# A change to a kernel

A Trainium2 kernel in raw Bass. Each change is traced through the code before it is run; then its result is given, and at the end why.

## The inputs

From the reference program:

~~~python
D_MODEL = 1024
BATCH = 1
SEQ = 512
DEPTH = 2
DEC_BATCH = 1
DEC_SEQ = 32
PAST_LEN = 128
CHUNK = 64
N_PAIRS = DEPTH // 2
EPS = 1e-6
NEG_INF = -1e30
ROPE_THETA = 500000.0
HEAD_DIM = 64
ROT_DIM = HEAD_DIM // 4
Q_BLOCK = 128
POOL_WINDOWS = (2, 4, 8, 16)
POOL_GROUP = D_MODEL // 8
D_A = len(POOL_WINDOWS) * POOL_GROUP
POOL_STATE = max(POOL_WINDOWS) - 1
H_B = D_MODEL // 128
HKV_B = 2
GQA_B = H_B // HKV_B
WINDOW = 128
WIN_CHUNKS = WINDOW // CHUNK
D_B = H_B * HEAD_DIM
D_EVEN_IN = D_A + D_B + 2 * HKV_B * HEAD_DIM
H_C = 4
DK_C = 64
DV_C = 128
GATE_RANK = 16
GATE_NORM = 16.0
D_CQK = H_C * DK_C
D_C = H_C * DV_C
H_D = 4
HD_D = 64
D_D = H_D * 2 * HD_D
D_ODD_IN = 2 * D_CQK + 2 * D_C + GATE_RANK + 3 * D_D
D_FF = 2816
CONV_W = 3
kernel_name = 'hybrid_streaming_encoder_step'
_drawn_inputs = setup_inputs
def setup_inputs(seed: int = 0) -> dict:
    key = jax.random.key(seed)
    ks = iter(list(jax.random.split(key, 32)))
    def nrm(shape, scale):
        return scale * jax.random.normal(next(ks), shape, jnp.float32)
    def gain(shape):
        return 1.0 + 0.05 * jax.random.normal(next(ks), shape, jnp.float32)
    swa_rows = min(WINDOW, PAST_LEN)
    return {
        'x_prompt': nrm((BATCH, SEQ, D_MODEL), 1.0),
        'x_sample': nrm((DEC_BATCH, DEC_SEQ, D_MODEL), 1.0),
        'cache_pool': nrm((N_PAIRS, DEC_BATCH, POOL_STATE, D_A), 1.0),
        'cache_swa_k': nrm((N_PAIRS, DEC_BATCH, swa_rows, HKV_B, HEAD_DIM), 1.0),
        'cache_swa_v': nrm((N_PAIRS, DEC_BATCH, swa_rows, HKV_B, HEAD_DIM), 1.0),
        'state_gla': nrm((N_PAIRS, DEC_BATCH, H_C, DK_C, DV_C), 0.5),
        'cache_diff_k': nrm((N_PAIRS, DEC_BATCH, PAST_LEN, H_D, 2, HD_D), 1.0),
        'cache_diff_v': nrm((N_PAIRS, DEC_BATCH, PAST_LEN, H_D, 2 * HD_D), 1.0),
        'cache_ffn_conv': nrm((DEPTH, DEC_BATCH, CONV_W - 1, D_FF), 1.0),
        'norm_mix_w': gain((DEPTH, D_MODEL)),
        'norm_ffn_w': gain((DEPTH, D_MODEL)),
        'final_norm_w': gain((D_MODEL,)),
        'even_w_in': nrm((N_PAIRS, D_MODEL, D_EVEN_IN), D_MODEL ** -0.5),
        'pool_w': nrm((N_PAIRS, len(POOL_WINDOWS), POOL_GROUP, POOL_GROUP), POOL_GROUP ** -0.5),
        'pool_scale': gain((N_PAIRS, D_A)),
        'swa_sinks': nrm((N_PAIRS, H_B), 1.0),
        'even_w_out': nrm((N_PAIRS, D_A + D_B, D_MODEL), (D_A + D_B) ** -0.5),
        'odd_w_in': nrm((N_PAIRS, D_MODEL, D_ODD_IN), D_MODEL ** -0.5),
        'gla_w_gate2': nrm((N_PAIRS, GATE_RANK, D_CQK), GATE_RANK ** -0.5),
        'gla_b_gate': nrm((N_PAIRS, D_CQK), 0.1),
        'gla_norm_w': gain((N_PAIRS, DV_C)),
        'diff_lambda': nrm((N_PAIRS, 4, HD_D), 0.1),
        'diff_norm_w': gain((N_PAIRS, 2 * HD_D)),
        'odd_w_out': nrm((N_PAIRS, D_C + D_D, D_MODEL), (D_C + D_D) ** -0.5),
        'ffn_w_up': nrm((DEPTH, D_MODEL, 2 * D_FF), D_MODEL ** -0.5),
        'ffn_conv_w': nrm((DEPTH, CONV_W, D_FF), 0.5),
        'ffn_conv_b': nrm((DEPTH, D_FF), 0.02),
        'ffn_w_down': nrm((DEPTH, D_FF, D_MODEL), D_FF ** -0.5),
    }
def setup_inputs(seed=0):
    import zlib
    import numpy as np
    out = dict(_drawn_inputs(seed))
    spreads = {}
    factors = {'swa_sinks': 8.0, 'gla_norm_w': 3.62, 'diff_norm_w': 3.914, 'ffn_conv_b': 3.719}
    for name, (base, spread) in spreads.items():
        noise = np.random.default_rng([zlib.crc32(name.encode()), seed]).standard_normal(out[name].shape)
        drawn = base * np.exp(spread * noise) if base else spread * noise
        out[name] = jnp.asarray(drawn.astype(out[name].dtype))
    for name, factor in factors.items():
        out[name] = (out[name] * factor).astype(out[name].dtype)
    return out
~~~

## The kernel

This version passes the check below. Parts that the changes do not touch are left out, as marked.

~~~python
import math
from contextlib import ExitStack
import concourse.bass as bass
import numpy as np
from concourse import mybir
F32 = mybir.dt.float32
F32R = mybir.dt.float32r
BF16 = mybir.dt.bfloat16
ALU = mybir.AluOpType
ACT = mybir.ActivationFunctionType
AX = mybir.AxisListType
P = 128
D, SEQ, SMP, PAST = 1024, 512, 32, 128
T = SEQ + SMP
HALF = T // 2
ONE, TWO = 304, 240
KC = D // P
FF = 2816
FC = FF // P
CHUNK = 64
EPS = 1e-6
NEG = -1e30
LAMBDA_INIT = 0.8 - 0.6 * math.exp(-0.3 * 1)
POOL_W = (2, 4, 8, 16)
PS = 15
UE = PS + SEQ + PS + SMP
GE = 2 + SEQ + 2 + SMP
CO = SEQ + 2 + SMP
KEYS = SEQ + PAST + SMP
THETA, ROT = 500000.0, 16
EVEN_IN, ODD_IN, OUT, UP, DOWN_PARTS = 10, 25, 8, 2 * FC, 3
DOWN = KC * DOWN_PARTS
DOWN_ORDER = [(0, 0), (0, 1), (1, 0), (1, 1), (0, 2), (1, 2)]
S_EVEN_OUT = EVEN_IN
S_UP = [EVEN_IN + OUT, 0]
S_DOWN = [S_UP[0] + UP, 0]
S_ODD_IN = S_DOWN[0] + DOWN
S_ODD_OUT = S_ODD_IN + ODD_IN
S_UP[1] = S_ODD_OUT + OUT
S_DOWN[1] = S_UP[1] + UP
NSLAB = S_DOWN[1] + DOWN
RING, RAW = 4, 2
PIECE = 512
COLS = {}
_at = 0
for _name, _n in (("ident", 128), ("ones", 128), ("causal", 128), ("norm", 5 * KC), ("conv_w", 2 * FC * 3),
                  ("conv_b", 2 * FC), ("conv_past", 2 * FC * 2), ("pool_scale", 4), ("sinks", 8),
                  ("b_gate", 2), ("gla_norm", 1), ("diff_norm", 1), ("eps", 1), ("inv_count", 64)):
    COLS[_name] = (_at, _at + _n)
    _at += _n
NCONST = _at
ODD_CHUNKS = ["cr"] + ["cq"] * 2 + ["ck"] * 2 + ["cv"] * 4 + ["dv", "dk"] * 4 + ["dq"] * 4
ODD_PROJ = len(ODD_CHUNKS)
V_KW0, V_ALL = 4, 7
T_STATES = [2, 4, 6, 8, 9]
X_ODD = 3 * KC
NEVEN, NODD, NOUT = 5, 4, 23
PARTNER = [(k + 8) % 16 if k < 16 else k for k in range(32)]
EXP_LN_SET = 6
GLA_SLOT0 = 10
VECTOR_LAST, POOL_LAST = [0, 2, 4, 6, 7], [1, 3, 5]
TILES = [(t * P, P if t < 4 else SMP) for t in range(5)]
def build(nc, io):
    ctx = ExitStack()
    with ctx:
        base = 16512
        top = [base]
        def at(name, shape, dt, offset):
            return nc.alloc_sbuf_tensor_at(name, shape, dt, offset=offset)
        def sb(name, shape, dt=F32):
            size = int(np.prod(shape[1:])) * (2 if dt == BF16 else 4)
            size = (size + 31) // 32 * 32
            t = at(name, shape, dt, top[0])
            top[0] += size
            return t
        x = sb("x", [P, KC, T])
        h_at = top[0]
        h_both = sb("h_both", [P, 2, KC, T], F32R)
        h_lo_at = h_at + KC * T * 4
        h_hi, h_lo = h_both[:, 0], h_both[:, 1]
        y_at = top[0]
        y_both = sb("y_both", [P, 2, FC, T], F32R)
        y_lo_at = y_at + FC * T * 4
        y_hi, y_lo = y_both[:, 0], y_both[:, 1]
        w_hi = sb("w_hi", [P, RING, 1024], F32R)
        w_lo = sb("w_lo", [P, RING, 1024], F32R)
        w_raw = sb("w_raw", [P, RAW, 1024])
        sumsq = sb("sumsq", [P, T])
        rstd = sb("rstd", [P, T])
        sq_at = top[0]
        sq = sb("sq", [P, 2, T])
        ffn_at = top[0]
        gate = [sb(f"gate{p}", [P, GE]) for p in range(2)]
        conv = [sb(f"conv{p}", [P, CO]) for p in range(2)]
        consts = sb("consts", [P, NCONST])
        tails = sb("tails", [P, FC, 4])
        mask_q = sb("mask_q", [P, 2, P], BF16)
        mask_k = sb("mask_k", [P, CHUNK], BF16)
        small = sb("small", [P, 2, 24])
        elast = sb("elast", [P, 2, 9])
        lam = sb("lam", [P, 8])
        tick = sb("tick", [1, 1])
        dnorm = sb("dnorm", [P, 1])
        assert top[0] <= nc.sbuf_usable_end, (top[0], nc.sbuf_usable_end)
        def const(name, *shape):
            a, b = COLS[name]
            v = consts[:, a:b]
            if len(shape) == 2:
                v = v.rearrange("p (a b) -> p a b", a=shape[0])
            if len(shape) == 3:
                v = v.rearrange("p (a b c) -> p a b c", a=shape[0], b=shape[1])
            return v
        ident, ones, causal = const("ident"), const("ones"), const("causal")
        norm_w = const("norm", 5, KC)
        conv_w, conv_b, conv_past = const("conv_w", 2, FC, 3), const("conv_b", 2, FC), const("conv_past", 2, FC, 2)
        eps = const("eps")
        def region(prefix, start, end):
            here = [start]
            def take(name, shape):
                t = at(prefix + name, shape, F32, here[0])
                here[0] += (int(np.prod(shape[1:])) * 4 + 31) // 32 * 32
                assert here[0] <= end, name
                return t
            return take
# ... lines 125 to 136 left out
        e_diff = r2("diff", [P, 4, T])
        first_sq = at("first_squares", [P, KC, T], F32, y_lo_at + 12 * T * 4)
        def sums(n):
            return KC * n - (KC - 1) if n else 0
# ... lines 141 to 176 left out
        gate_rest, val_rest = sumsq[:, 0:TWO], sumsq[:, TWO:2 * TWO]
        o_s_in = sb("sample_state", [P, 256])
        o_s_out = o_wg
        psum = ctx.enter_context(nc.psum_tensor("psum", [P, 8, 512], F32))
        def pair(k):
            return psum[:, 2 * k:2 * k + 2, 0:HALF]
        def pieces(k):
            return [(psum[:, 2 * k, 0:HALF], 0, HALF),
                    (psum[:, 2 * k + 1, 0:SEQ - HALF], HALF, SEQ - HALF),
                    (psum[:, 2 * k + 1, SEQ - HALF:HALF], SEQ, SMP)]
        def halves(v):
            return v.rearrange("p (h t) -> p h t", h=2)
        def sem(name):
            return ctx.enter_context(nc.semaphore(name))
# ... lines 191 to 199 left out
        turned, side_mm = sem("turned"), sem("side_mm")
        s_ready, p_turned, o_ready = sem("s_ready"), sem("p_turned"), sem("o_ready")
        att_ready, og_ready = sem("att_ready"), sem("og_ready")
        head_sum = sem("head_sum")
        act, vec = sem("act"), sem("vec")
        sq_ready, rms_ready, h_hi_done = sem("sq_ready"), sem("rms_ready"), sem("h_hi_done")
        evac = sem("evac")
        silu_in, gated = sem("silu_in"), sem("gated")
        gla_hi, gla_lo = sem("gla_hi"), sem("gla_lo")
        v_out = sem("v_out")
        e_ready, pT_out, y_hi_done = sem("e_ready"), sem("pT_out"), sem("y_hi_done")
        gate_l, decays = sem("gate_l"), sem("decays")
        gelu_ready, ffn_hi = sem("gelu_ready"), sem("ffn_hi")
        gate_out, val_out = sem("gate_out"), sem("val_out")
        hsq_ready, hrms_ready = sem("hsq_ready"), sem("hrms_ready")
        setup = sem("setup")
        sum_add, h_ready = sem("sum_add"), sem("h_ready")
        x_upd, x_low = sem("x_upd"), sem("x_low")
        diff_ready = sem("diff_ready")
        y_lo_done = sem("y_lo_done")
        negm, p_norm = sem("negm"), sem("p_norm")
        gate_z, cum_ready, gla_in = sem("gate_z"), sem("cum_ready"), sem("gla_in")
        att_out, st_ready = sem("att_out"), sem("st_ready")
        head_out = sem("head_out")
        og_read, head_y = sem("og_read"), sem("head_y")
        gate_apart, val_apart = sem("gate_apart"), sem("val_apart")
        edge_in, tap_ready = sem("edge_in"), sem("tap_ready")
        conv_ready, y_f, y_ready = sem("conv_ready"), sem("y_f"), sem("y_ready")
        lam_sum, lam_exp = sem("lam_sum"), sem("lam_exp")
        in_cache = sem("in_cache")
        y_out, y_out_pool = sem("y_out"), sem("y_out_pool")
        last_rstd, x_weighed = sem("last_rstd"), sem("x_weighed")
        x_one, sq_one = sem("x_one"), sem("sq_one")
        EU = [(b, c) for b in range(5) for c in range(2)]
        OU = [(b, h) for b in range(5) for h in range(4)]
        EVEN_FILL = {0: 0, 1: 1, 2: 2, 4: 3, 6: 4, 8: 5, 9: 6}
        ODD_FILL = {-1: (0, 8), 0: (1, 2), 1: (1, 2), 2: (1, 1), 3: (1, 3), 4: (1, 3), 5: (1, 3), 6: (1, 3),
                    7: (1, 1), 8: (0, 1), 9: (0, 1)} | {u: (1, 1) for u in range(10, 20)}
        FILL_SIZE = [KC] * 4 + [4] * KC
        fill_at, fill_end, done, item = {}, {}, 0, 0
        for u in range(-1, 20):
            for place in range(2):
# ... lines 242 to 244 left out
                if done == FILL_SIZE[item]:
                    fill_end[u] = item
                    done, item = 0, item + 1
        assert done == 0 and item == 10
        def even_block(b):
            if b == 4:
                return (SEQ, SMP), (SEQ, PAST + SMP), [("cache", P), (4, SMP)]
            lo = max(b - 1, 0)
            return (b * P, P), (lo * P, (b + 1 - lo) * P), [(t, P) for t in range(lo, b + 1)]
        def odd_block(b):
            if b == 4:
                return (SEQ, SMP), (SEQ, PAST + SMP), [("cache", P), (4, SMP)]
            return (b * P, P), (0, (b + 1) * P), [(t, P) for t in range(b + 1)]
        def s_even(u):
            b = u % 2
            return psum[:, 2 * b:2 * b + 2, :].rearrange("p c (h k) -> p (c h) k", h=2)
        class Order:
            def __init__(self, eng, own):
                self.eng, self.own, self.n = eng, own, {}
                self.last = None
            def __call__(self, ins, sem_=None):
                s = self.own if sem_ is None else sem_
                ins.then_inc(s, 1)
                self.n[s.name] = self.n.get(s.name, 0) + 1
                self.last = (s, self.n[s.name])
                return self.n[s.name]
            def wait(self):
                self.eng.wait_ge(*self.last)
        def in_acc(first, n):
            return 1 if first and n == 2 else 2 + n % 2
        def settle(eng):
            eng.wait_ge(in_const, 16)
        block = ctx.enter_context(nc.Block())
        @block.sync
        def _(sp):
            def load(s, r):
                sp.dma_start(w_raw[:, r], io["weights"][s]).then_inc(in_w[r], 16)
            load(0, 0)
            for c in range(KC):
                sp.dma_start(x[:, c], io["x"][:, c]).then_inc(in_x[c], 16)
            load(1, 1)
            for s in range(RAW, RING):
                sp.wait_ge(w_ready, s - RAW + 1)
                load(s, s % RAW)
            with sp.Fori(1, NSLAB // RING) as i:
                for k in range(RING):
                    sp.wait_ge(w_ready, RING * i + (k - RAW + 1))
                    load(RING * i + k, k % RAW)
            for s in range(NSLAB // RING * RING, NSLAB):
                sp.wait_ge(w_ready, s - RAW + 1)
                load(s, s % RAW)
            for n in range(max(len(VECTOR_LAST), len(POOL_LAST))):
                for chunks, done in ((VECTOR_LAST, y_out), (POOL_LAST, y_out_pool)):
                    if n < len(chunks):
                        c = chunks[n]
                        sp.wait_ge(done, n + 1)
# ... lines 301 to 303 left out
        def _(pool):
# ... lines 305 to 323 left out
            for k in range(RING):
                if k == 2:
                    pool.wait_ge(h_ready, KC)
                split(0, k, first=True)
            first_odd = S_ODD_IN // RING
            with pool.Fori(1, first_odd + 1) as i:
# ... lines 330 to 346 left out
        def _(pe):
            def tiles(acc, s, pairs, first, last):
                for n, (kt, xh, xl) in enumerate(pairs):
                    wh = w_hi[:, s % RING, kt * P:(kt + 1) * P]
                    wl = w_lo[:, s % RING, kt * P:(kt + 1) * P]
                    for half in range(2):
                        cols = slice(half * HALF, (half + 1) * HALF)
                        out = psum[:, 2 * acc + half, 0:HALF]
                        pe.matmul(out, wh, xh[:, cols], start=first and n == 0, stop=False)
                        pe.matmul(out, wh, xl[:, cols], start=False, stop=False)
                        ins = pe.matmul(out, wl, xh[:, cols], start=False, stop=last and n == len(pairs) - 1)
                return ins
            def tiles_apart(acc, s, kt, both, first, last):
                wh = w_hi[:, s % RING, kt * P:(kt + 1) * P]
                wl = w_lo[:, s % RING, kt * P:(kt + 1) * P]
                one = psum[:, 2 * acc, 0:ONE]
                two = psum[:, 2 * acc + 1, 0:2 * TWO].rearrange("p (h t) -> p h t", h=2)
                pe.matmul(one, wh, both[:, 0, 0:ONE], start=first, stop=False)
                pe.matmul(one, wh, both[:, 1, 0:ONE], start=False, stop=False)
                pe.matmul(two, wh, both[:, :, ONE:T], start=first, stop=False)
                pe.matmul(one, wl, both[:, 0, 0:ONE], start=False, stop=last)
                return pe.matmul(two[:, 0], wl, both[:, 0, ONE:T], start=False, stop=last)
            def low_rank(acc, s, c):
                wh = w_hi[:, s % RING, c * P:c * P + 48]
                for half in range(2):
                    cols = slice(half * HALF, (half + 1) * HALF)
                    out = psum[0:48, 2 * acc + half, 0:HALF]
                    pe.matmul(out, wh, h_hi[:, c, cols], start=c == 0, stop=False)
                    ins = pe.matmul(out, wh, h_lo[:, c, cols], start=False, stop=c == KC - 1)
                return ins
            def h_tiles(c0, c1):
                return [(c, h_hi[:, c], h_lo[:, c]) for c in range(c0, c1)]
            def total(n, acc):
                pe.wait_ge(sum_add, sums(n + 1))
                for half in range(2):
                    ins = pe.matmul(psum[:, 2 * acc + half, 0:HALF], ones, sumsq[:, half * HALF:(half + 1) * HALF],
                                    start=True, stop=True)
                ins.then_inc(sum_ready, 1)
            def in_projection(n_norm, s0, ev0, chunks, side):
                for n in range(chunks):
                    pe.wait_ge(w_ready, s0 + n + 1)
                    if n >= (2 if n_norm else 3):
                        pe.wait_ge(evac, ev0 + n - 1)
                    ahead = 2 if n_norm and n == 1 else 0
                    if n_norm and n == 0:
                        pe.wait_ge(stacked, 1)
                    for c in range(ahead, KC):
                        if n_norm and n == 0 and c == KC - 2:
                            pe.wait_ge(w_ready, s0 + 2)
                            tiles(in_acc(False, 1), s0 + 1, h_tiles(0, 2), True, False)
                        if n == 0:
                            pe.wait_ge(h_ready, KC * n_norm + c + 1)
                        if n_norm and n == 0:
                            ins = low_rank(in_acc(False, n), s0 + n, c)
                        else:
                            ins = tiles(in_acc(n_norm == 0, n), s0 + n, h_tiles(c, c + 1), c == 0, c == KC - 1)
                        if n_norm == 0 and n == 2 and c == 1:
                            total(n_norm, 0)
                    ins.then_inc(slab_done, 1)
                    if n_norm and n == 0:
                        total(n_norm, 0)
                    side(n)
            def out_chunk(s, m, acc, yh, yl, c0):
                pe.wait_ge(w_ready, s + 1)
                part = [(4 * (m % 2) + c, yh[:, c0 + c], yl[:, c0 + c]) for c in range(4)]
                tiles(acc, s, part, True, True).then_inc(slab_done if m % 2 else mid_done, 1)
            def ffn(layer, n_norm, upd0):
                s0, d0, f0 = S_UP[layer], S_DOWN[layer], FC * layer
                def up(i, k, fresh=False):
                    pe.wait_ge(w_ready, RING * i + (s0 + k + 1))
                    if not fresh:
                        pe.wait_ge(val_out if k % 2 else gate_out, 2 * i + (f0 + k // 2 - 1))
                    for c in range(KC):
                        ins = tiles_apart(k, s0 + k, c, h_both[:, :, c], c == 0, c == KC - 1)
                    ins.then_inc(slab_done, 1)
# ... lines 422 to 428 left out
                total(n_norm, 3)
                up(0, 2, fresh=True)
                pe.wait_ge(rms_ready, n_norm + 1)
                up(0, 3, fresh=True)
                with pe.Fori(1, FC // 2) as i:
                    for k in range(RING):
                        up(i, k)
                def down(i, q):
                    for at_, (half, part) in enumerate(DOWN_ORDER):
                        j, k = 2 * q + half, 2 * DOWN_PARTS * q + at_
                        pe.wait_ge(w_ready, 4 * DOWN_PARTS * i + (d0 + k + 1))
                        lo, hi = 8 * part, min(8 * part + 8, FC)
                        if part == 0:
                            pe.wait_ge(x_upd, 4 * i + (upd0 + j - 1))
                            if j < 2:
                                pe.wait_ge(val_out, f0 + FC - 1)
                        for f in range(lo, hi):
                            if j == 0:
                                pe.wait_ge(y_ready, f0 + f + 1)
                            ins = tiles_apart(half, d0 + k, f - lo, y_both[:, :, f], f == 0, f == FC - 1)
                        ins.then_inc(slab_done, 1)
                with pe.Fori(0, 2) as i:
                    for q in range(2):
                        down(i, q)
            pe.wait_ge(in_const, 16)
            pe.wait_ge(setup, 1)
            def pool_product(g, acc):
                pe.wait_ge(diff_ready, g if g else 4)
                for half in range(2):
                    ins = pe.matmul(psum[:, 2 * acc + half, 0:HALF], e_wpool[:, g],
                                    e_diff[:, g, half * HALF:(half + 1) * HALF], start=True, stop=True)
                ins.then_inc(side_mm, 1)
            def even_side(n):
                if n == 4:
                    pe.wait_ge(evac, 4)
                    pe.wait_ge(rms_ready, 1)
                    for t, (c, w) in enumerate(TILES):
                        ins = pe.transpose(psum[0:w, t // 4, (t % 4) * P:(t % 4 + 1) * P], e_vT[:, c:c + w], ident)
                    ins.then_inc(turned, 1)
                if 6 <= n < 9:
                    g = n - 5
# ... lines 470 to 477 left out
            def even_scores(u):
# ... lines 479 to 485 left out
                S = s_even(u)
                for j in range(2):
                    for g in range(2):
                        rows = slice(64 * g, 64 * g + 64)
                        ins = pe.matmul(S[0:nq, 2 * g + j, 0:nk], e_qT[rows, 2 * c + j, q0:q0 + nq], e_kT[rows, k0:k0 + nk],
                                        start=True, stop=b == 4)
                        if b == 4 and j == 1:
                            ins.then_inc(s_ready, 1)
                    if b < 4:
                        for g in range(2):
                            rows = slice(64 * g, 64 * g + 64)
                            ins = pe.matmul(S[0:nq, 2 * g + j, nk - CHUNK:nk], mask_q[rows, 0], mask_k[rows],
                                            start=False, stop=b == 0)
                            if b > 0:
                                ins = pe.matmul(S[0:nq, 2 * g + j, 0:CHUNK], mask_q[rows, 1], mask_k[rows],
                                                start=False, stop=True)
                            if j == 1:
                                ins.then_inc(s_ready, 1)
            def even_values(u):
                b, c = EU[u]
                (_, nq), _, runs = even_block(b)
                pe.wait_ge(pT_out, u + 1)
                if c == 0 and b >= 2:
                    pe.wait_ge(y_lo_done, 4 + b - 1)
                for kb, (t, kn) in enumerate(runs):
# ... lines 511 to 516 left out
            def out_fill(s_out, m, upd0, ev):
                if m >= 1:
                    pe.wait_ge(x_upd, upd0 + m)
                elif s_out == S_EVEN_OUT:
                    pe.wait_ge(y_lo_done, 4)
                else:
                    pe.wait_ge(evac, ev)
                out_chunk(s_out + m // 2, m, 3, y_hi, y_lo, 0)
# ... lines 525 to 551 left out
            def turn(src, waits):
                for s, v in waits:
                    pe.wait_ge(s, v)
                for t, (c, w) in enumerate(TILES):
                    ins = pe.transpose(psum[0:w, t // 4, (t % 4) * P:(t % 4 + 1) * P], src[:, c:c + w], ident)
                ins.then_inc(turned, 1)
            def odd_side(n):
                if n == 1:
                    pe.wait_ge(in_odd, 16 * NODD)
                    pe.wait_ge(evac, EVEN_IN + 1)
                    for j in range(2):
                        for half in range(2):
                            ins = pe.matmul(psum[:, 2 * j + half, 0:HALF], o_wg[0:48, j * P:(j + 1) * P],
                                            o_cr[0:48, half * HALF:(half + 1) * HALF], start=True, stop=True)
                    ins.then_inc(side_mm, 1)
                if 6 <= n < 10:
# ... lines 568 to 580 left out
                if n >= GLA_SLOT0:
                    k = n - GLA_SLOT0
                    if k % 2 == 0:
                        if k >= 2:
# ... lines 585 to 588 left out
                            for p in range(2):
                                ins = pe.matmul(psum[:, 2 + p, 256:256 + 2 * w], ones, sq_h[:, 2 * w * p:2 * w * (p + 1)],
                                                start=True, stop=True)
                            ins.then_inc(head_sum, 1)
                        if k // 2 < 5:
# ... lines 594 to 598 left out
            def stage_a(t):
# ... lines 600 to 605 left out
                for j in range(2):
                    for p in range(2):
                        pe.matmul(psum[0:w, p, j * w:(j + 1) * w], o_kd[64 * p:64 * p + 64, j, c0:c0 + w],
                                  o_q[64 * p:64 * p + 64, j, c0:c0 + w], start=True, stop=True)
                for cc in range(2 if t < 4 else 1):
                    r = slice(64 * cc, 64 * cc + min(w, 64))
                    for j in range(2):
                        for p in range(2):
                            e = 2 * p + j
                            ins = pe.matmul(psum[64 * p:64 * p + 64, cc, 256 + j * P:256 + (j + 1) * P],
                                            o_kw[r, t, j * P + 64 * p:j * P + 64 * p + 64],
                                            o_cv[r, t, e * P:(e + 1) * P], start=True, stop=True)
                ins.then_inc(att_ready, 1)
            def stage_b(t):
# ... lines 620 to 640 left out
            def odd_scores(u):
# ... lines 642 to 652 left out
                for c in (1, 0):
                    rows = slice(64 * c, 64 * c + 64)
                    S = psum[0:nq, 2 * (u % 2) + c, 0:nk]
# ... lines 656 to 661 left out
            def odd_values(u):
                b, h = OU[u]
                (_, nq), _, runs = odd_block(b)
                pe.wait_ge(pT_out, 10 + u + 1)
                if h == 0 and b >= 1:
                    pe.wait_ge(head_out, b)
                for kb, (t, kn) in enumerate(runs):
                    v = d_vc[0:kn, h * P:(h + 1) * P] if t == "cache" else o_dv[0:kn, t, h * P:(h + 1) * P]
                    ins = pe.matmul(psum[:, 4, h * nq:(h + 1) * nq], v, d_probsT[u % 2][0:kn, kb * nq:(kb + 1) * nq],
                                    start=kb == 0, stop=kb == len(runs) - 1)
                ins.then_inc(o_ready, 1)
            def odd_head_sums(b):
                nq = TILES[b][1]
                pe.wait_ge(hsq_ready, 5 + b + 1)
                pe.matmul(psum[:, 5, 0:4 * nq], ones, sq_h[:, 0:4 * nq], start=True, stop=True).then_inc(head_sum, 1)
            def gate_fill(e, k0, k1):
                s = S_ODD_IN + ODD_PROJ + e
                if k0 == 0:
                    pe.wait_ge(w_ready, s + 1)
                    pe.wait_ge(evac, EVEN_IN + ODD_PROJ + e if e else EVEN_IN + ODD_PROJ - 1)
                ins = tiles(3, s, h_tiles(k0, k1), k0 == 0, k1 == KC)
                if k1 == KC:
                    ins.then_inc(slab_done, 1)
# ... lines 685 to 698 left out
            def odd_fill(u, place):
                item, k0, k1 = fill_at[u, place]
                if item < 4:
                    gate_fill(item, k0, k1)
                else:
                    gla_fill(item - 4, k0, k1)
# ... lines 705 to 707 left out
            for u, (b, h) in enumerate(OU):
# ... lines 709 to 719 left out
                odd_fill(u, 1)
                if h == 1 and b >= 1:
                    odd_head_sums(b - 1)
            odd_values(19)
# ... lines 724 to 731 left out
            pe.wait_ge(sum_add, sums(5) - 1)
            pe.matmul(psum[:, 4, 0:ONE], ones, sumsq[:, 0:ONE], start=True, stop=False)
            pe.matmul(psum[:, 5, 0:TWO], ones, sumsq[:, ONE:T], start=True, stop=False)
            pe.wait_ge(sq_one, 1)
            pe.matmul(psum[:, 4, 0:ONE], ones, sq[:, (KC - 1) % 2, 0:ONE], start=False, stop=True).then_inc(sum_ready, 1)
            pe.wait_ge(sq_ready, KC * 5)
            pe.matmul(psum[:, 5, 0:TWO], ones, sq[:, (KC - 1) % 2, ONE:T], start=False, stop=True).then_inc(sum_ready, 1)
        @block.scalar
        def _(ac):
            o = Order(ac, act)
            loop = [None]
            def square(c, n, i=None):
                if i is not None:
                    settle(ac)
                o(ac.activation(sq[:, c % 2], x[:, c] if i is None else x[:, 4 * i + c], ACT.Square), sq_ready)
            def norm_hi(c, n, i=None):
                ch = c if i is None else 4 * i + c
                if i is not None:
                    settle(ac)
                w = norm_w[:, n, c:c + 1] if i is None else norm_w[:, n, bass.ds(ch, 1)]
                ac.activation(h_hi[:, ch], x[:, ch], ACT.Copy, scale=w).then_inc(h_hi_done, 1)
            def rms(n, acc):
                if n:
                    load_tables(EXP_LN_SET)
                ac.wait_ge(sum_ready, n + 1)
                o(ac.activation(halves(rstd), pair(acc), ACT.Ln, bias=eps, scale=1.0 / D))
                o.wait()
                o(ac.activation(rstd[:, :], rstd[:, :], ACT.Exp, scale=-0.5), rms_ready)
            def load_tables(which):
                nc.scalar.add_instruction(mybir.InstLoadActFuncSet(
                    name=nc.get_next_instruction_name(), engine=mybir.EngineType.Activation,
                    act_func_set_id=which, ins=[], outs=[]))
            def dma(dst, src, s):
                ac.dma_start(dst, src).then_inc(s, 16)
            def ffn(layer, n_norm, upd0):
                s0, d0, f0, g0 = S_UP[layer], S_DOWN[layer], FC * layer, sums(n_norm + 1)
                def high(i, p):
                    ac.wait_ge(y_f, 2 * i + (f0 + p))
                    settle(ac)
                    ac.activation(y_hi[:, 2 * i + (p - 1)], sq[:, 1 - p], ACT.Copy).then_inc(ffn_hi, 1)
# ... lines 772 to 814 left out
                ac.wait_ge(sum_add, g0 + c - 1)
                ac.activation(sq[:, c % 2, 0:ONE], x[:, c, 0:ONE], ACT.Square).then_inc(sq_one, 1)
                ac.wait_ge(x_upd, upd0 + c + 1)
                ac.activation(sq[:, c % 2, ONE:T], x[:, c, ONE:T], ACT.Square).then_inc(sq_ready, 1)
                ac.wait_ge(sum_ready, 5)
                o(ac.activation(rstd[:, 0:ONE], psum[:, 4, 0:ONE], ACT.Ln, bias=eps, scale=1.0 / D))
# ... lines 821 to 826 left out
            def out_norm(n, upd0, early):
                for m in range(KC):
                    ac.wait_ge(x_upd, upd0 + m + 1)
                    if m < early:
                        norm_hi(m, n)
                    ac.wait_ge(sum_add, sums(n) + m - 1)
                    square(m, n)
                for m in range(early, KC):
                    norm_hi(m, n)
            dma(consts[:, :], io["consts"], in_const)
            load_tables(EXP_LN_SET)
            ac.wait_ge(in_const, 16)
            for c in range(KC):
                ac.wait_ge(in_x[c], 16)
                norm_hi(c, 0)
                o(ac.activation(first_sq[:, c], x[:, c], ACT.Square), sq_ready)
            dma(e_u[:, :, PS + SEQ:2 * PS + SEQ], io["pool_past"], in_even)
            dma(e_wpool[:, :, :], io["pool_w"], in_even)
            dma(e_vc[:, :], io["swa_v"], in_even)
            dma(e_rope[:, :, :], io["rope"], in_even)
            dma(e_kT[:, SEQ:SEQ + PAST], io["swa_k"], in_even)
            rms(0, 0)
            def pooled(p, g, acc):
                ac.wait_ge(side_mm, p)
                ac.activation(halves(y_hi[:, g]), pair(acc), ACT.Copy,
                              scale=const("pool_scale")[:, g:g + 1]).then_inc(y_hi_done, 1)
            for n in range(EVEN_IN - 1):
                if n == 4:
                    ac.wait_ge(turned, 1)
                    ac.activation(e_v[:, 0:4], psum[:, 0, :].rearrange("p (t f) -> p t f", t=4), ACT.Copy)
                    ac.activation(e_v[0:SMP, 4], psum[0:SMP, 1, 0:P], ACT.Copy).then_inc(v_out, 1)
# ... lines 858 to 866 left out
            def even_exp(u):
# ... lines 868 to 872 left out
                S = s_even(u)
# ... lines 874 to 880 left out
            def even_turned(u):
                b, _ = EU[u]
                (_, nq), _, runs = even_block(b)
                ac.wait_ge(p_turned, u + 1)
                if u >= 2:
                    ac.wait_ge(o_ready, u - 1)
                for kb, (_, kn) in enumerate(runs):
                    ins = ac.activation(probsT[u % 2][0:kn, kb, 0:4 * nq], psum[0:kn, 2 * (u % 2) + kb, 0:4 * nq],
                                        ACT.Copy)
                ins.then_inc(pT_out, 1)
# ... lines 891 to 918 left out
            def turned_out(dst, h, count):
                ac.wait_ge(turned, count)
                o(ac.activation(dst[:, 0:4, h * P:(h + 1) * P],
                                psum[:, 0, :].rearrange("p (t f) -> p t f", t=4), ACT.Copy))
                ac.activation(dst[0:SMP, 4, h * P:(h + 1) * P], psum[0:SMP, 1, 0:P], ACT.Copy).then_inc(v_out, 1)
            for n in range(ODD_PROJ):
# ... lines 925 to 950 left out
                if n >= GLA_SLOT0:
                    k = n - GLA_SLOT0
                    t = (k - 1) // 2
                    if k % 2 == 1:
# ... lines 955 to 958 left out
                        ac.activation(sq_h[:, 0:4 * w].rearrange("p (c n) -> p c n", c=2), psum[:, 2:4, 0:2 * w],
                                      ACT.Square).then_inc(hsq_ready, 1)
                    elif k >= 2:
                        c0, w = TILES[t]
# ... lines 963 to 966 left out
                        ac.activation(r_g[:, 0:4 * w], r_g[:, 0:4 * w], ACT.Exp, scale=-0.5).then_inc(hrms_ready, 1)
                    if n >= 2 and ODD_CHUNKS[n - 2] == "dv":
                        turned_out(o_dv, t, 6 + t)
                        if t == 3:
# ... lines 971 to 977 left out
            def odd_exp(u):
                b, h = OU[u]
                (_, nq), (_, nk), _ = odd_block(b)
                sm = small[0:nq, u % 2]
                if u >= 2:
                    ac.wait_ge(p_turned, 10 + u - 1)
                ac.wait_ge(negm, 20 + u + 1)
                for c in (1, 0):
                    ac.activation(d_probs[u % 2][0:nq, c, 0:nk], psum[0:nq, 2 * (u % 2) + c, 0:nk],
                                  ACT.Exp, bias=sm[:, 4 + c:5 + c], scale=0.125,
                                  accum_out=sm[:, 8 + c:9 + c]).then_inc(e_ready, 1)
# ... lines 989 to 1001 left out
            def head_squares(b):
                nq = TILES[b][1]
                ac.wait_ge(head_out, b + 1)
                ac.wait_ge(head_sum, 5 + b)
                ac.activation(sq_h[:, 0:4 * nq], head_t[:, 0:4 * nq], ACT.Square).then_inc(hsq_ready, 1)
            def head_rstd(b):
                nq = TILES[b][1]
                ac.wait_ge(head_sum, 5 + b + 1)
                o(ac.activation(r_h[:, 0:4 * nq], psum[:, 5, 0:4 * nq], ACT.Ln, bias=eps, scale=1.0 / P))
                o.wait()
                ac.activation(r_h[:, 0:4 * nq], r_h[:, 0:4 * nq], ACT.Exp, scale=-0.5).then_inc(hrms_ready, 1)
            def head_hi(b):
                q0, nq = TILES[b]
                ac.wait_ge(head_y, 5 + b + 1)
                ac.activation(d_hi[:, :, q0:q0 + nq], head_t[:, 0:4 * nq].rearrange("p (h q) -> p h q", h=4),
                              ACT.Copy).then_inc(y_hi_done, 1)
            def gate_silu(e):
                ac.wait_ge(evac, EVEN_IN + ODD_PROJ + e + 1)
                ac.activation(g_raw[:, e], g_raw[:, e], ACT.Silu).then_inc(silu_in, 1)
                load_tables(EXP_LN_SET)
            def gate_hi(e):
                ac.wait_ge(gated, e + 1)
                ac.activation(y_hi[:, e], o_og[:, e], ACT.Copy).then_inc(gla_hi, 1)
            odd_exp(0)
            odd_exp(1)
            for u, (b, h) in enumerate(OU):
# ... lines 1028 to 1030 left out
                if fill_end.get(u - 2, 4) < 4:
                    gate_hi(fill_end[u - 2])
                if h == 0 and b >= 1:
                    head_squares(b - 1)
                if h == 2 and b >= 1:
                    head_rstd(b - 1)
                if h == 3 and b >= 1:
                    head_hi(b - 1)
                if u + 2 < len(OU):
# ... lines 1040 to 1051 left out
        def _(ve):
            o = Order(ve, vec)
            def clear_sum(n):
                if n:
                    ve.wait_ge(sum_ready, n)
                o(ve.memset(sumsq[:, :], 0.0))
            def add_square(c, n, i=0):
                ve.wait_ge(sq_ready, 4 * i + (KC * n + c + 1))
                ve.tensor_tensor(sumsq[:, :], sumsq[:, :], sq[:, c % 2], ALU.add).then_inc(sum_add, 1)
            def norm_low(c, n, i=None):
                ch = c if i is None else 4 * i + c
                ve.wait_ge(h_hi_done, KC * n + c + 1 if i is None else 4 * i + (KC * n + c + 1))
                if i is not None:
                    settle(ve)
                w = norm_w[:, n, c:c + 1] if i is None else norm_w[:, n, bass.ds(ch, 1)]
                ve.scalar_tensor_tensor(h_lo[:, ch], x[:, ch], w, h_hi[:, ch].bitcast(F32),
                                        ALU.mult, ALU.subtract).then_inc(h_ready, 1)
            def inverse_rms(n):
                ve.wait_ge(rms_ready, n + 1)
            def grouped(dst, acc, gap):
                for src, c, w in pieces(acc):
                    at_ = c + gap + (gap if c >= SEQ else 0)
                    ins = ve.tensor_tensor(dst[:, at_:at_ + w], src, rstd[:, c:c + w], ALU.mult)
                return ins
            def add_out(slab, value, acc, m):
                ve.wait_ge(slab, value)
                ve.tensor_tensor(halves(x[:, m]), halves(x[:, m]), pair(acc), ALU.add).then_inc(x_upd, 1)
            def out_first(s0, m, mid0, upd0):
                if m >= 0:
                    add_out(slab_done if m % 2 else mid_done, (s0 if m % 2 else mid0) + m // 2 + 1, 3, m)
# ... lines 1082 to 1097 left out
            def ffn(layer, n_norm, upd0):
                s0, d0, f0 = S_UP[layer], S_DOWN[layer], FC * layer
                def low(i, p):
                    f = 2 * i + (p - 1)
                    ve.wait_ge(ffn_hi, 2 * i + (f0 + p))
                    settle(ve)
                    ve.tensor_tensor(y_lo[:, f], sq[:, 1 - p], y_hi[:, f].bitcast(F32), ALU.subtract).then_inc(y_ready, 1)
                def fold(acc, rest):
                    two = psum[:, 2 * acc + 1, 0:TWO]
                    ve.tensor_tensor(two, two, rest, ALU.add).then_inc(vec, 1)
                    return two
                def chunk(i, p):
# ... lines 1110 to 1112 left out
                    def tap(j):
                        return conv_w[:, layer, one, j]
                    ve.wait_ge(slab_done, 4 * i + (s0 + 2 * p + 1))
                    if layer or not (isinstance(i, int) and i == 0):
                        ve.wait_ge(conv_ready, 2 * i + (f0 + p - 1))
                    settle(ve)
# ... lines 1119 to 1139 left out
                    ve.wait_ge(slab_done, 4 * i + (s0 + 2 * p + 2))
                    if layer or not (isinstance(i, int) and i == 0):
                        ve.wait_ge(y_ready, 2 * i + (f0 + p - 1))
                    ve.tensor_tensor(sq[:, p, 0:ONE], psum[:, 4 * p + 2, 0:ONE], rstd[:, 0:ONE], ALU.mult)
# ... lines 1144 to 1165 left out
                def down(i, j):
                    ve.wait_ge(slab_done, 12 * i + (d0 + 6 * (j // 2) + 4 + j % 2 + 1))
                    xm, acc = x[:, 4 * i + j], 2 * (j % 2)
                    if n_norm == 3 and 4 * i + j == KC - 1:
                        ve.tensor_tensor(xm[:, 0:ONE], xm[:, 0:ONE], psum[:, acc, 0:ONE], ALU.add).then_inc(x_one, 1)
                        ve.tensor_tensor(xm[:, ONE:T], xm[:, ONE:T], psum[:, acc + 1, 0:TWO], ALU.add).then_inc(x_low, 1)
                    else:
                        ve.tensor_tensor(xm[:, ONE:T], xm[:, ONE:T], psum[:, acc + 1, 0:TWO], ALU.add).then_inc(x_low, 1)
                        ve.tensor_tensor(xm[:, 0:ONE], xm[:, 0:ONE], psum[:, acc, 0:ONE], ALU.add)
                    ve.wait_ge(x_low, 4 * i + (KC * layer + j + 1))
                    settle(ve)
                    ve.tensor_tensor(xm[:, ONE:T], xm[:, ONE:T], psum[:, acc + 1, TWO:2 * TWO],
                                     ALU.add).then_inc(x_upd, 1)
                    if n_norm < 3:
                        norm_low(j, n_norm + 1, i)
                    if n_norm < 3 or 4 * i + j < KC - 1:
                        ve.wait_ge(sum_add, 4 * i + (sums(n_norm + 1) + j))
                        add_square(j, n_norm + 1, i)
                if n_norm < 3:
                    with ve.Fori(0, 2) as i:
                        for j in range(4):
                            down(i, j)
                else:
                    for m in range(KC):
                        down(m // 4, m % 4)
            o(ve.memset(mask_q[:, :, :], 0.0))
            o(ve.memset(mask_k[:, :], 0.0))
            o.wait()
            for r in (0, 64):
                o(ve.memset(mask_q[r:r + 1, 0, 0:CHUNK], 1.0))
                o(ve.memset(mask_q[r:r + 1, 1, CHUNK:P], 1.0))
                o(ve.memset(mask_k[r:r + 1, :], NEG))
            o(ve.memset(e_u[:, :, 0:PS], 0.0))
            ve.nop().then_inc(setup, 1)
            for c in range(KC):
                norm_low(c, 0)
            ve.wait_ge(sq_ready, KC)
            o(ve.tensor_tensor(first_sq[:, 0:4], first_sq[:, 0:4], first_sq[:, 4:8], ALU.add))
            o.wait()
            o(ve.tensor_tensor(first_sq[:, 0:2], first_sq[:, 0:2], first_sq[:, 2:4], ALU.add))
            o.wait()
            ve.tensor_tensor(sumsq[:, :], first_sq[:, 0], first_sq[:, 1], ALU.add).then_inc(sum_add, 1)
            inverse_rms(0)
            def scale_rope(rope):
                for k in range(2):
                    o(ve.tensor_tensor(rope[:, k], rope[:, k], rstd[:, :], ALU.mult))
# ... lines 1212 to 1245 left out
            def pooled_low(p, g, acc):
                ve.wait_ge(y_hi_done, p)
                o(ve.scalar_tensor_tensor(halves(y_lo[:, g]), pair(acc), const("pool_scale")[:, g:g + 1],
                                          halves(y_hi[:, g]).bitcast(F32), ALU.mult, ALU.subtract), y_lo_done)
            for n in range(EVEN_IN):
                acc = in_acc(True, n)
                ve.wait_ge(slab_done, n + 1)
                if n < 3 or n == 9:
# ... lines 1254 to 1297 left out
            def even_low(b):
                (q0, nq), _, _ = even_block(b)
                ve.wait_ge(y_hi_done, 4 + b + 1)
                o(ve.tensor_tensor(h_lo[:, 4:8, q0:q0 + nq], psum[:, 4 + b % 2, 0:4 * nq].rearrange("p (j q) -> p j q", j=4),
                                   h_hi[:, 4:8, q0:q0 + nq].bitcast(F32), ALU.subtract), y_lo_done)
# ... lines 1303 to 1306 left out
            for u, (b, c) in enumerate(EU):
                if u + 1 < len(EU):
                    even_normalise(u + 1)
                if u in EVEN_FILL:
                    out_first(S_EVEN_OUT, EVEN_FILL[u], 0, 0)
                if c == 0 and b >= 1:
                    even_low(b - 1)
                if u + 2 < len(EU):
# ... lines 1315 to 1435 left out
            def odd_max(u):
                b, h = OU[u]
                (_, nq), (_, nk), _ = odd_block(b)
                sm = small[0:nq, u % 2]
                ve.wait_ge(s_ready, 20 + 2 * u + 2)
                o(ve.tensor_reduce(sm[:, 0:2], psum[0:nq, 2 * (u % 2):2 * (u % 2) + 2, 0:nk], AX.X, ALU.max))
                o.wait()
                o(ve.tensor_scalar(sm[:, 4:6], sm[:, 0:2], -0.125, None, ALU.mult), negm)
            def odd_normalise(u):
                b, h = OU[u]
                (_, nq), (_, nk), _ = odd_block(b)
                sm = small[0:nq, u % 2]
                p0, p1 = d_probs[u % 2][0:nq, 0, 0:nk], d_probs[u % 2][0:nq, 1, 0:nk]
                ve.wait_ge(e_ready, 20 + 2 * u + 2)
                o(ve.reciprocal(sm[:, 20:22], sm[:, 8:10]))
                o.wait()
                o(ve.tensor_scalar(p1, p1, sm[:, 21:22], lam[0:nq, 5:6], ALU.mult, ALU.mult))
                o.wait()
                o(ve.scalar_tensor_tensor(p0, p0, sm[:, 20:21], p1, ALU.mult, ALU.subtract), p_norm)
            def head_copy(b):
                nq = TILES[b][1]
                ve.wait_ge(o_ready, 10 + 4 * b + 4)
                if b:
                    ve.wait_ge(y_lo_done, 9 + b)
                o(ve.tensor_copy(head_t[:, 0:4 * nq], psum[:, 4, 0:4 * nq]), head_out)
            def head_scale(b):
                nq = TILES[b][1]
                ve.wait_ge(hrms_ready, 5 + b + 1)
                o(ve.scalar_tensor_tensor(head_t[:, 0:4 * nq], head_t[:, 0:4 * nq], dnorm[:, :], r_h[:, 0:4 * nq],
                                          ALU.mult, ALU.mult), head_y)
            def head_low(b):
                q0, nq = TILES[b]
                ve.wait_ge(y_hi_done, 9 + b + 1)
                o(ve.tensor_tensor(d_lo[:, :, q0:q0 + nq], head_t[:, 0:4 * nq].rearrange("p (h q) -> p h q", h=4),
                                   d_hi[:, :, q0:q0 + nq].bitcast(F32), ALU.subtract), y_lo_done)
            def gate_in(e):
                ve.wait_ge(slab_done, S_ODD_IN + ODD_PROJ + e + 1)
                o(ve.tensor_tensor(halves(g_raw[:, e]), pair(3), halves(rstd), ALU.mult), evac)
            def gate_mix(e):
                ve.wait_ge(silu_in, e + 1)
                o(ve.tensor_tensor(o_og[:, e], o_og[:, e], g_raw[:, e], ALU.mult), gated)
            def gate_low(e):
                ve.wait_ge(gla_hi, e + 1)
                o(ve.tensor_tensor(y_lo[:, e], o_og[:, e], y_hi[:, e].bitcast(F32), ALU.subtract), gla_lo)
# ... lines 1480 to 1518 left out
_INS = {"x": (P, KC, T), "weights": (NSLAB, P, 1024), "consts": (P, NCONST), "pool_w": (P, 4, P),
        "swa_v": (P, P), "rope": (P, 2, T), "swa_k": (P, P), "pool_past": (P, 4, PS), "gate_w": (48, 256),
        "lambda": (P, 256), "state": (P, 256), "diff_k": (P, 4, P), "diff_v": (P, 512)}
_OUTS = {"y": (P, KC * T), "pool_new": (P, 4, 2, PS), "swa_v_new": (2, P, P), "swa_k_new": (P, 2, P),
# ... lines 1523 to 1529 left out
    def columns(m):
        return m.reshape(m.shape[0] // P, P, m.shape[1] // P, P).transpose(2, 1, 0, 3)
# ... lines 1532 to 1534 left out
    def out_slabs(m, s):
        for half in range(2):
            t = m[512 * half:512 * (half + 1)].reshape(4, P, 4, 2, P)
            w[s + 4 * half:s + 4 * half + 4] = t.transpose(2, 1, 3, 0, 4).reshape(4, P, KC, P)
# ... lines 1539 to 1563 left out
    def put(name, v):
        c[:, COLS[name][0]:COLS[name][1]] = v
    def chunked(v):
        return v.reshape(-1, P).T
# ... lines 1568 to 1614 left out
    def g(n):
        s = slice(0, SEQ) if n == 0 else slice(SEQ, T)
        return (pool[n], k[n], v[n], st[n], dk[s][None, None], dv[s][None, None], ffn[n])
    return tuple(np.ascontiguousarray(a) for a in (y[None, 0:SEQ], y[None, SEQ:T], *g(0), *g(1)))
def kernel(**inputs):
    import concourse.bacc as bacc
    from concourse.bass_utils import run_bass_kernel_spmd
    nc = bacc.Bacc("TRN2", target_bir_lowering=False, num_devices=1)
    arrays = lay_out(inputs)
    io = {n: nc.dram_tensor(f"in_{n}", s, F32, kind="ExternalInput").ap() for n, s in _INS.items()}
    io |= {n: nc.dram_tensor(f"out_{n}", s, F32, kind="ExternalOutput").ap() for n, s in _OUTS.items()}
    build(nc, io)
    r = run_bass_kernel_spmd(nc, [{f"in_{n}": arrays[n] for n in _INS}], core_ids=[0])
    return take_out({n: r.results[0][f"out_{n}"] for n in _OUTS})
~~~

## The check

Each version is built for the chip and then run in the instruction-level simulator with its race detector on. The run must end, and the outputs must be finite and agree with the reference within bounds. A version can fail by a data race, a semaphore race, a deadlock, NaN or inf, wrong values, a read of memory that it has not written, or a refusal by the build. The simulator fills memory that was never written with NaN and refuses most reads of bytes that still belong to an earlier tile. The race detector takes semaphore waits and drains, with what follows from them, as order. Queue order serves between TensorE's matmuls and transposes, except in the row-tile case below; on another engine it does not order a compute instruction's write after an earlier compute instruction's read, whatever the distance. It also counts as data races, when nothing orders them, two engines on one PSUM bank and 32-partition quadrant, reads included; two matmuls from different row tiles of one tiling mode into one bank and quadrant; and two Pool instructions in which different Q7 cores both read or both write the same 16 partitions, the cores being counted from each operand's start partition. A wait on an engine's compute instruction covers its earlier compute instructions. Most reads of SBUF or PSUM bytes last written under another tensor's name are refused, padding included.

## Change 1, to the kernel above

~~~diff
--- before.py
+++ after.py
@@ -40,6 +40,7 @@
 S_DOWN[1] = S_UP[1] + UP
 NSLAB = S_DOWN[1] + DOWN
 RING, RAW = 4, 2
+WARM = 52
 PIECE = 512
 COLS = {}
 _at = 0
@@ -281,8 +282,9 @@
                 sp.dma_start(w_raw[:, r], io["weights"][s]).then_inc(in_w[r], 16)
             load(0, 0)
             for c in range(KC):
+                if c == 2:
+                    load(1, 1)
                 sp.dma_start(x[:, c], io["x"][:, c]).then_inc(in_x[c], 16)
-            load(1, 1)
             for s in range(RAW, RING):
                 sp.wait_ge(w_ready, s - RAW + 1)
                 load(s, s % RAW)
@@ -400,7 +402,7 @@
                             ins = low_rank(in_acc(False, n), s0 + n, c)
                         else:
                             ins = tiles(in_acc(n_norm == 0, n), s0 + n, h_tiles(c, c + 1), c == 0, c == KC - 1)
-                        if n_norm == 0 and n == 2 and c == 1:
+                        if n_norm == 0 and n == 2 and c == 2:
                             total(n_norm, 0)
                     ins.then_inc(slab_done, 1)
                     if n_norm and n == 0:
@@ -450,8 +452,11 @@
                 with pe.Fori(0, 2) as i:
                     for q in range(2):
                         down(i, q)
+            pe.wait_ge(setup, 1)
+            for _ in range(WARM):
+                pe.matmul(psum[:, 7, 0:2 * P], mask_q[:, 0], mask_q[:, :, :].rearrange("p a b -> p (a b)"),
+                          start=True, stop=True)
             pe.wait_ge(in_const, 16)
-            pe.wait_ge(setup, 1)
             def pool_product(g, acc):
                 pe.wait_ge(diff_ready, g if g else 4)
                 for half in range(2):
@@ -839,6 +844,10 @@
             for c in range(KC):
                 ac.wait_ge(in_x[c], 16)
                 norm_hi(c, 0)
+                if c == 1:
+                    for k in range(2):
+                        o(ac.activation(first_sq[:, k], x[:, k], ACT.Square), sq_ready)
+            for c in range(2, KC):
                 o(ac.activation(first_sq[:, c], x[:, c], ACT.Square), sq_ready)
             dma(e_u[:, :, PS + SEQ:2 * PS + SEQ], io["pool_past"], in_even)
             dma(e_wpool[:, :, :], io["pool_w"], in_even)
~~~

### Trace

1. The hunks, in order.
- Hunk 1 adds the Python constant `WARM = 52`.
- Hunk 2 (sync) moves `load(1, 1)` from after all eight x loads to between `x[:, 1]` and `x[:, 2]`. It touches `w_raw[:, 1]`, `in_w[1]` and `in_x[c]`.
- Hunk 3 (PE) issues `total(0, 0)` after c == 2 instead of c == 1 of chunk n == 2. It touches banks 0 and 1, `sumsq`, `sum_add` and `sum_ready`.
- Hunk 4 (PE) places the wait on `setup` first, then 52 bf16 matmuls from `mask_q` into `psum[:, 7, 0:256]`, then the `in_const` wait.
- Hunk 5 (scalar) changes the order of the eight squares into `first_sq` among the eight `norm_hi`. It touches `first_sq`, `sq_ready` and `h_hi_done`.

2. Hunk 2. The new sync order is w0, x0, x1, w1, x2 to x7. Slot `w_raw[:, 1]` has no earlier user, so `load(1, 1)` needs no wait in either place. Each DMA increments its own semaphore (`in_w[1]`, `in_x[c]`) by 16, so the new issue order cannot let one load's completions fill another's count. The loop that follows starts at s = 2 with `sp.wait_ge(w_ready, 1)`, and s = 3 waits for 2. Both loads 0 and 1 are issued before that, so the splitter is never starved. The body of `split` is left out, but its inputs keep their semaphores and values.

3. Hunk 3, values. `total(0, 0)` waits for `sum_add >= sums(1)`, which is 8 - 7 = 1. The vector engine supplies it after `ve.wait_ge(sq_ready, KC)` and the three folds of `first_sq`. Could the later place close a cycle? At n == 2 the PE has already met `w_ready >= 3`. For n < 3 there is no evac wait. For n == 2 and c == 2 nothing between the old and new place waits on anything, because `h_ready` is waited only at n == 0. So `total` is reached with three more matmuls per half done and still precedes n == 3, whose `pe.wait_ge(evac, 2)` needs `rms_ready` and hence `sum_ready`. No cycle arises.

4. Hunk 3, banks. `in_acc(True, 2)` is 1, so the interrupted accumulation is in banks 2 and 3. `total(0, 0)` writes banks 0 and 1. Its `start=True` clears written bits only over its own bank, as the Trainium skill's PSUM page states for the zero region, so the partial sums of chunk 2 survive. The scalar Ln reads `pair(0)`, banks 0 and 1, after `sum_ready >= 1`, while PE stays in banks 2 and 3. The next printed user of banks 0 and 1 is `even_side(4)`, which waits `rms_ready >= 1`. That closes the bank question.

5. Hunk 4, operand legality. `mask_q` is BF16 [128, 2, 128]. The stationary operand is [128, 128], and the moving one is [128, 256] through a contiguous rearrange. The output is 256 fp32, 1024 of 2048 bytes of bank 7. Both operands have the same dtype and start at partition 0, and the output starts there too. One bank, fewer than 512 columns: legal. All 128 rows are used, so no different row tiles appear.

6. Hunk 4, contents. Who writes `mask_q` before the read? `ve.memset(mask_q[:, :, :], 0.0)` covers every byte, then rows 0 and 64 receive 1.0 in the two halves. `NEG` goes to `mask_k` only. The products are finite, and no byte is unwritten. Nothing printed overwrites `mask_q` later.

7. Hunk 4, order of the mask reads. The signal is `ve.nop().then_inc(setup, 1)`, after the memsets. Does it cover them? The skill's PSUM page warns that an increment on a trailing nop can fire while the earlier engine instruction is in flight. In the old order the `in_const` wait preceded use, and the first mask reader, `even_scores`, came long after `h_ready` waits on vector instructions behind the memsets. Now the first read rests on the nop alone. On silicon this is a real exposure: the last small memsets could still be running. Its effect there would be confined to the numbers in bank 7, which are scratch.

8. The same access under the check. The check states that a wait on an engine's compute instruction covers its earlier compute instructions, and it takes semaphore waits as order. The nop is issued on the vector engine after all memsets, the only writers of `mask_q`. By that rule `setup >= 1` orders all of them before the warm matmuls. The two 1.0 memsets after `o.wait()` are covered equally. Whether the detector treats a nop as an exception is not shown, so some doubt stays here.

9. Hunk 4, bank 7. Could another engine be in bank 7 at this time? The first uses by other engines follow `slab_done`: chunk 1 has accumulator 3, banks 6 and 7, and its reader waits `slab_done >= 2`. That increment is on a PE matmul behind all 52 warm ones. Chunk 1 opens with `start=True` at c == 0, over `psum[:, 7, 0:272]`, so the warm results in columns 0 to 255 are overwritten, not added. Between TensorE instructions queue order serves. Each warm matmul has `start=True, stop=True`, so no group is left open.

10. Hunk 4, waits. The old pair `in_const`, `setup` is still complete before any use of `ones` or `ident`. The warm block waits only on vector work that waits on nothing, so no new cycle arises. Semaphore counts are untouched, since the warm matmuls increment nothing.

11. Hunk 5, by hand. c = 0: wait `in_x[0]`, `norm_hi(0)`. c = 1: wait `in_x[1]`, `norm_hi(1)`, then squares 0 and 1. c = 2 to 7: `norm_hi` only. Then squares 2 to 7. Squares: 2 + 6 = 8, so `sq_ready` reaches 8 and `h_hi_done` reaches 8 in chunk order. Square k reads `x[:, k]` after `in_x[k]` was waited for on the same engine in each case. `act` also ends with the same count.

12. Hunk 5, consumers. `norm_low(c, 0)` waits `h_hi_done >= c + 1` and reads x, `norm_w` and `h_hi` only, all delivered. The fold waits `sq_ready >= 8`, so all of `first_sq` is written before `first_sq[:, 0:4]` is updated. Did anything lean on `h_hi_done` or `h_ready` implying squares? Pool waits `h_ready >= 8` before splitting slab 2, but the split writes the weight ring, whose tensors lie apart from `first_sq` inside `y_both`. The pool's lines 305 to 323 are left out. The scalar DMAs to the even buffers still follow every square, so their place relative to the last square is the same.

13. Weighing. No certain fault is found. The counts agree, the new total keeps clear of banks 2 and 3, and bank 7 is re-opened by a start on the same queue. The riskiest access is the warm read of `mask_q`, closed for the check by `pe.wait_ge(setup, 1)` against the nop behind the memsets; if anything fails first, it would be a data race there. The forecast is a pass.

Verdict before the run: it passes the check (chance of passing: 80 in 100).

### Result

The version failed with a data race.

~~~text
RaceCondition: Single-core race (core 0)
READ(mask_q_64) without proper synchronization with prior op WRITE(mask_q_64) which is DVE instruction #3, but this READ is only synchronized with DVE instructions through #2.
Prior Instruction I-6523 : DVE Memset wait:S[vec]>=2 out=[dt.bfloat16@mask_q_64_set:[[256, 1], [1, 64]]] mode=Const constant=16256  update:S[vec]++1
Current Instruction I-385 :  PE Matmult wait:S[setup]>=1 out=[dt.float32@psum_set+3584:[[4096, 128], [1, 256]]] in=[dt.bfloat16@mask_q_64_set:[[256, 128], [1, 256]], dt.bfloat16@mask_q_64_set:[[256, 128], [1, 128]]] start_tensor_calc=True stop_tensor_calc=True tile_size=(128, 128) tile_position=(0, 0) 
~~~

## Trying a fix

Step 7 found it; step 8 wrongly dismissed it. DVE #3 is the first 1.0 memset of row 64, `mask_q_64` likely; synchronization through #2 is the existing `o.wait()`. The early `setup` wait in hunk 4 exposes this. The nop must wait for all nine memsets.

~~~diff
--- before.py
+++ after.py
@@ -1206,4 +1206,5 @@
                 o(ve.memset(mask_k[r:r + 1, :], NEG))
             o(ve.memset(e_u[:, :, 0:PS], 0.0))
+            o.wait()
             ve.nop().then_inc(setup, 1)
             for c in range(KC):
~~~

The added `o.wait()` holds the nop until `vec` reaches 9: two clearing memsets, six in the loop and one on `e_u`. `setup` then carries every mask write to the PE. No count changes, and the wait depends only on vector work already issued, so no cycle appears. The remaining risk is a fault that the race hid in the warm matmuls or the reordered squares; the printed waits show none. Chance of passing: 90 in 100.

The patched version passed the check.

The run confirms that waiting before the nop closes the race; it was not run on a chip. The patch cures it and keeps all of change 1, though no run tested another hunk alone. "of row 64" is false: #3 is row 0, and `mask_q_64` names the whole tensor. "must wait for all nine" overstates: #7 is the last `mask_q` write, so #8 and #9 are extra waiting. "The early `setup` wait in hunk 4 exposes this" is loose: the early read of `mask_q` exposes the race. With the warm matmuls behind both waits in their old order, the nop would still vouch for none of the 1.0 memsets.

## Why change 1 failed

The deciding rule is from the Trainium skill's PSUM page: a nop's increment is no completion signal for the engine instructions before it. Before the change, `pe.wait_ge(h_ready, KC * n_norm + c + 1)` in the first projection protected the mask reads: `norm_low` raises `h_ready` on a vector instruction issued after all the memsets. The missing order is real on a chip too, but the outputs should not change (not run).

The trace in hindsight. Step 8 went wrong, and step 13 rested on it. Step 8 applied "a wait on an engine's compute instruction covers its earlier compute instructions" to `ve.nop()`, as if a sequencer nop were an engine instruction. The missing wait could be seen in the code: `o.wait()` stands before the 1.0 memsets, and none stood between them and the nop. Step 8 also speaks of two 1.0 memsets; the loop `for r in (0, 64)` issues four into `mask_q`. Step 10 says that the vector work "waits on nothing", but the 1.0 memsets wait for `vec` to reach 2; that is the vector engine's own earlier work, so no cycle follows.

Step 7 names the `in_const` wait as part of the old order, but that wait is on a DMA and orders no memset. The `h_ready` waits, which it also names, did the work, and the warm matmuls were placed before them. No fault showed in the other hunks, and the patched version keeps them.

To carry over. When a change adds a read ahead of the waits that guarded the earlier readers, or moves one there, find the increment that now guards it. If that increment sits on a nop, count only the instructions that the engine's waits before the nop, or a drain there, cover.
